# A change to a kernel

A Trainium2 kernel in raw Bass. Each change is traced through the code before it is run; then its result is given, and at the end why.

## The inputs

From the reference program:

~~~python
D_MODEL = 2048
BATCH = 1
SEQ = 256
DEPTH = 1
CONV_CH = 1024
CONV_K = 31
N_HEADS = 8
QK_NOPE = 128
QK_ROPE = 64
V_HEAD = 128
QK_HEAD = QK_NOPE + QK_ROPE
Q_LORA = 768
KV_LORA = 512
ATTN_CH = N_HEADS * V_HEAD
MIX_WIDTH = CONV_CH + ATTN_CH
IN_COLS = 2 * CONV_CH + Q_LORA + KV_LORA + QK_ROPE
ROPE_THETA = 10000.0
Q_BLOCK = 128
D_FF = ((8 * D_MODEL // 3 + 255) // 256) * 256
EPS = 1e-6
HEAD_DIM = 128
N_GDN_HEADS = 8
N_MOBA_HEADS = 8
GDN_WIDTH = N_GDN_HEADS * HEAD_DIM
MOBA_WIDTH = N_MOBA_HEADS * HEAD_DIM
MIX_WIDTH_2 = GDN_WIDTH + MOBA_WIDTH
IN_PROJ_WIDTH = 4 * GDN_WIDTH + 2 * N_GDN_HEADS + 3 * MOBA_WIDTH
GDN_CONV = 4
GDN_CHUNK = 64
MOBA_BLOCK = 256
MOBA_TOPK = 3
MOBA_Q_CHUNK = 64
REL_BUCKETS = 32
REL_MAX_DIST = 128
MEM_LEN = 256
N_XATTN_HEADS = 4
XATTN_WIDTH = N_XATTN_HEADS * HEAD_DIM
D_FF_2 = 5632
FFN_CONV = 3
NEG = -1e30
_drawn_inputs = setup_inputs
def setup_inputs(seed=0):
    out = dict(first_inputs(seed))
    for name, value in second_inputs(seed + 1).items():
        if name != "x":
            out[name + "_2"] = value
    return out
def setup_inputs(seed=0):
    import zlib
    import numpy as np
    out = dict(_drawn_inputs(seed))
    spreads = {}
    factors = {'conv_ln_b': 3.629,
     'mix_norm_g_2': 4.787,
     'gdn_norm_g_2': 8.0,
     'moba_norm_g_2': 23.018,
     'xattn_norm_g_2': 8.0,
     'mem_norm_g_2': 8.0,
     'ffn_norm_g_2': 6.32,
     'ffn_conv_b_2': 22.25,
     'final_norm_g_2': 8.026}
    for name, (base, spread) in spreads.items():
        noise = np.random.default_rng([zlib.crc32(name.encode()), seed]).standard_normal(out[name].shape)
        drawn = base * np.exp(spread * noise) if base else spread * noise
        out[name] = __import__('jax').numpy.asarray(drawn.astype(out[name].dtype))
    for name, factor in factors.items():
        out[name] = (out[name] * factor).astype(out[name].dtype)
    return out
~~~

## The kernel

This version passes the check below. Parts that the changes do not touch are left out, as marked.

~~~python
import math
from contextlib import ExitStack
import numpy as np
import concourse.bass as bass
from concourse import mybir
F32 = mybir.dt.float32
F32R = mybir.dt.float32r
I32 = mybir.dt.int32
ACT = mybir.ActivationFunctionType
ALU = mybir.AluOpType
AX = mybir.AxisListType
P = 128
T = 256
TT = T // P
D = 2048
DC = D // P
# ... lines 17 to 28 left out
W = 512
KC = 4
RAW = 4
HALF = 2
HIS = 4
KB = 1024
# ... lines 35 to 80 left out
        self.tiles = sum(g["tiles"] for g in groups)
# ... lines 82 to 101 left out
def build(nc, A, out):
    with ExitStack() as ctx:
# ... lines 104 to 119 left out
        w_raw = sb("w_raw", [P, RAW, KC, W], F32, a_raw)
        w_lo = sb("w_lo", [P, RAW, KC, W], F32R, a_raw)
        w_hi = sb("w_hi", [P, HIS, HALF, W], F32R, room(HIS * 4 * KB))
        a_ar = room(88 * KB)
        h2 = sb("h2", [P, FC, 2, T], F32R, a_ar)
        ar = sb("ar", [P, 88, T], F32, a_ar)
# ... lines 126 to 145 left out
        MEM = 57
# ... lines 147 to 153 left out
        ZA, ZZ, BA, ZB, VN2 = 0, 0, 32, 33, 49
# ... lines 155 to 169 left out
        xm2 = sb("xm2", [P, DC, 2, T], F32R, a_ar + 24 * KB)
# ... lines 171 to 174 left out
        def w_cols(w, at, width):
            v = w.rearrange("(c p) n -> p c n", p=P)
            return lambda i, k0, kn: [(slice(0, kn), slice(0, width), v[:, k0:k0 + kn, at:at + width])]
        def w_loop(w, at, step=W):
            v = w.rearrange("(c p) n -> p c n", p=P)
            return lambda i, k0, kn: [(slice(0, kn), slice(0, W), v[:, k0:k0 + kn, bass.ds(i * step + at, W)])]
        def w_heads(w, per, h0, n, off, width):
            v = w.rearrange("(c p) (h d) -> p c h d", p=P, d=per)
            return lambda i, k0, kn: [
                (k, slice(0, n * width), v[:, k0 + k, h0:h0 + n, off:off + width]) for k in range(kn)]
        def w_twice(w, at, shift):
            v = w.rearrange("(c p) n -> p c n", p=P)
# ... lines 187 to 194 stand in the diff
            for gr in g.groups:
                if gr["t"] <= j < gr["t"] + gr["tiles"]:
                    return gr, j - gr["t"]
        def gr_parts(g, j):
            return group_of(g, j)[0]["parts"]
        def slot(g, j):
            return (j + g.shift) % RAW
        x2_ = x2
        def x2c(k):
            return x2[:, k]
        def h2c(k):
            return h2[:, k]
        XO2 = DC - XH
        GEMMS = [
            Gemm("conv_in", 1, [group(w_cols(A["w_in"], c, W), 4, kind=kind, banks=2 * n)
                                for n, (c, kind) in enumerate(((0, "tval"), (1024, "tglu"), (512, "tval"), (1536, "tglu")))],
                 x2c, column=0),
            Gemm("latents", 1, [group(w_cols(A["w_in"], 2048, W), 4, out=(ar, Z1 + 16, 0)),
                                group(w_cols(A["w_in"], 2560, W), 4, out=(ar, Z1 + 20, 0)),
                                group(w_cols(A["w_in"], 3072, 320), 4, at=[0, 128, 192], out=(ar, Z1 + 24, 0))],
                 x2c, rs_x),
            Gemm("uq", 1, [group(w_heads(A["w_uq"], 192, h0, n, off, width), 2, 3, out=(ar, Q1 + at, 0), parts=3)
                           for h0, n, off, width, at in ((0, 4, 0, 128, 0), (4, 4, 0, 128, 4), (0, 8, 128, 64, 8))],
                 lambda k: xq1[:, k], rs_x),
            Gemm("ukv", 1, [group(w_heads(A["w_ukv"], 256, h0, 4, 0, 128), 1, out=(ar, K1 + h0, 0), parts=4) for h0 in (4, 0)] +
                           [group(w_heads(A["w_ukv"], 256, h0, 4, 128, 128), 1, out=(ar, VN1 + h0 // 2, H // 2), kind="v", parts=4)
                            for h0 in (4, 0)],
                 lambda k: x2c(6 + k), rs_kv, column=1),
            Gemm("w_out", 1, [group(attn_first(w_cols(A["w_out"], W * c, W), p0), tiles, out=(ar, M1 + 4 * c, 0), kind=kind, p0=p0, banks=2 * c)
                              for p0, tiles, kind, cs in ((0, 2, "part", (0, 1, 2)), (8, 2, "sum", (0, 1, 2)), (0, 4, "sum", (3,)))
                              for c in cs],
                 lambda p: x2c((p + 8) % DC), form="narrow"),
            Gemm("ffn", 11, [group(w_loop(A["w_gate"], 0), 4, kind="tgate", banks=0),
# ... lines 228 to 234 stand in the diff
                             [group(w_cols(A["w_in_2"], 4112 + (4 + k) * W, W), 4, out=(ar, VN2 + 2 * k, H // 2), kind="v") for k in range(2)] +
                             [group(w_cols(A["w_in_2"], 3072 + k * W, W), 4, out=(ar, ZZ + 4 * k, 0)) for k in range(2)],
                 x2c, rs_x, form="narrow", column=3),
            Gemm("w_out_2", 2, [group(w_loop(A["w_out_2"], b * P, 2 * W), 4, out=(xt, 0 + b, 8), kind="add")
                        for b in (0, 4)], x2c),
            Gemm("xkv", 1, [group(w_cols(A["w_xkv_2"], 0, W), 4, out=(ar, XK, 0)),
                           group(w_cols(A["w_xkv_2"], W, W), 4, out=(ar, XVN, XH // 2), kind="v")], lambda k: xm2[:, k], rs_x, column=4),
            Gemm("xq", 1, [group(w_cols(A["w_xq_2"], 0, W), 4, out=(ar, XQ, 0))], x2c, rs_x, form="narrow"),
            Gemm("xo", 1, [group(w_cols(A["w_xo_2"], 512 * n, W), 1, out=(xt, 4 * n, 0), kind="add",
                                 banks=4 + 2 * (n % 2)) for n in range(4)], lambda k: x2c(XO2 + k), form="narrow"),
            Gemm("ffn_2", 11, [group(w_loop(A["w_gate_2"], 0), 4, kind="gate2"),
                               group(w_loop(A["w_up_2"], 0), 4, kind="up")], x2c, rs_x),
            Gemm("down_2", 1, [group(w_cols(A["w_down_2"], W * q, W), 11, kind="fin", banks=2 * (q % 2)) for q in range(4)], h2c),
        ]
        G = {g.name: g for g in GEMMS}
        tiles = prods = ops = groups = hidden = 0
# ... lines 251 to 253 left out
        for n, g in enumerate(GEMMS):
            g.before = GEMMS[n - 1] if n else None
            g.u0, g.p0, g.e0, g.g0, g.f0, g.slot0 = tiles, prods, ops, groups, hidden, list(slots)
# ... lines 257 to 260 left out
            for k, gr in enumerate(g.groups):
                gr["form"] = "swap" if gr["kind"] in ("v", "tok", "fin", "tgate", "tup", "tval", "tglu") else g.form
                gr["t"], gr["e"], gr["n"] = at, 2 * k, k - (3 if g.name == "w_out" else 0)
                if gr["banks"] is None:
                    gr["banks"] = (4 if g.form == "wide" else 2) * side
                    side = 1 - side
                at += gr["tiles"]
                g.per_unit += [len(gr["at"])] * (2 * gr["tiles"])
            assert g.turns == 1 or len(g.groups) % 2 == 0
            g.ops = 2 * len([gr for gr in g.groups if not (gr["kind"] == "tok" and gr is g.groups[-1])]) if g.name != "w_out" else 0
            for gr in g.groups:
                mine = range(gr["banks"], gr["banks"] + (4 if gr["form"] == "wide" else 2))
# ... lines 273 to 289 left out
        w_loaded = [sem(f"w_loaded{s}") for s in range(RAW)]
        w_first = sem("w_first")
        hi_done = sem("hi_done")
        lo_done = sem("lo_done")
        products = sem("products")
# ... lines 295 to 305 left out
        def landed(g, i, j):
            s = slot(g, j)
            n = sum(gr_parts(g, k) for k in range(j + 1) if slot(g, k) == s)
# ... lines 309 to 311 left out
        def used(g, i, u, lag):
# ... lines 313 to 318 left out
            return AHEAD_P + g.p0 + sum(own) - back + i * g.products
        def slot_lag(g, i, j):
            if j >= RAW or not g.before:
                return RAW
            last = g.before if first_turn(i) else g
            return j + last.tiles - max(k for k in range(last.tiles) if slot(last, k) == slot(g, j))
        def load(sp, g):
            def body(i):
                for j in range(g.tiles):
                    gr, jj = group_of(g, j)
                    sp.wait_ge(products, used(g, i, 2 * j, 2 * slot_lag(g, i, j) - 1))
                    if g.name == "conv_in" and j == 0:
                        for k0, done in ((0, w_first), (HALF, w_loaded[slot(g, 0)])):
                            for ks, cs, src in gr["src"](i, k0, HALF):
# ... lines 333 to 360 stand in the diff
            if M == 1:
                return 0, 1, slice(b * P, (b + 1) * P), ps[:, gr["banks"]:gr["banks"] + 1, :]
            n = min(2, M - 2 * b)
            if gr["form"] == "narrow":
                return 2 * b, n, slice(0, T), ps[:, gr["banks"] + b, 0:n * T].rearrange("p (c t) -> p c t", c=n)
            first = gr["banks"] + 2 * b
            return 2 * b, n, slice(0, T), ps[:, first:first + n, :]
        def group_ready(eng, g, i, gr, b):
            last = AHEAD_P + g.p0 + sum(g.per_unit[:2 * (gr["t"] + gr["tiles"]) - 1]) + i * g.products
            eng.wait_ge(products, last + min(2 * b + 2, len(gr["at"])))
        def evicted_by(g, i, gr):
            return g.e0 + gr["e"] + 2 + i * g.ops
        def evict_act(act, g, i, gr):
            e = g.e0 + gr["e"] + i * g.ops
            M = len(gr["at"])
# ... lines 376 to 389 left out
            if gr["kind"] == "tglu":
                yield from glu_act(act, g, gr)
                return
            if gr["kind"] == "tgate":
                yield from tgate_evict_act(act, g, i, gr)
# ... lines 395 to 398 left out
            if gr["form"] == "wide":
                if g.e0 + gr["e"] > 0:
                    act.wait_ge(evicted, e)
                for b in range(2):
                    c, n, h, banks = pair(gr, b)
                    group_ready(act, g, i, gr, b)
                    nc.scalar.activation(half[:, c:c + n, h], banks[:, :, h], ACT.Copy).then_inc(half_out, 1)
            yield
            if g.name in STREAM_STAT:
                name = STREAM_STAT[g.name]
                r, before, parts = STATS[name]
# ... lines 410 to 424 left out
                if name in POST_GAIN:
                    act.wait_ge(squares, squares_before(name) + q + 1)
                    for m in range(M):
                        first = COLUMNS[POST_GAIN[name]][0] + 4 * gr["n"] + m
                        w = cols[:, first + 8 * i:first + 8 * i + 1] if isinstance(i, int) else cols[:, bass.ds(i * 8 + first, 1)]
                        nc.scalar.activation(y[:, m, :], y[:, m, :], ACT.Copy, scale=w).then_inc(geared, 1)
# ... lines 431 to 438 left out
            if gr["kind"] == "up":
# ... lines 440 to 442 left out
                nc.scalar.activation(h2[:, bass.ds(i * 4, 4), 0, :] if not isinstance(i, int) else h2[:, 4 * i:4 * i + 4, 0, :], up[:], ACT.Copy).then_inc(hid_hi, 1)
        def mix_evict(act, g, i, gr):
            r, before, parts = STATS["mix"]
# ... lines 446 to 450 left out
            where, base_c, _ = gr["out"]
            for b in range(2):
                c, n, _, bank = pair(gr, b)
# ... lines 454 to 462 left out
        def evict_dve(dve, g, i, gr):
# ... lines 464 to 490 left out
            M = len(gr["at"])
# ... lines 492 to 499 left out
                    nc.vector.tensor_scalar(where[:, c:c + 2, :].rearrange("p c t -> p (c t)"), ps[:, gr["banks"] + t, :],
                                            rs_col[:, g.column, t:t + 1], None, ALU.mult).then_inc(evicted, 1)
                return
            if gr["form"] == "narrow" and kind == "add":
                _, base_c, step = gr["out"]
                for b in range(2):
                    c, n, _, bank = pair(gr, b)
# ... lines 507 to 520 left out
            if kind == "add":
                _, base_c, step = gr["out"]
                a0 = g.a0 + gr["e"] + i * g.ops
                def add_low(b):
                    c, n, _, banks = pair(gr, b)
                    x = chunk(xt, base_c + c, step, i, n)
                    dve.wait_ge(half_out, h0 + b + 1)
                    nc.vector.tensor_tensor(x, x, banks[:, :, T:2 * T], ALU.add).then_inc(add_half, 1)
                def add_high(b):
                    c, n, _, _ = pair(gr, b)
# ... lines 531 to 546 left out
            if kind == "gate2":
                dve.wait_ge(hid_hi, f)
                dst, whole = (lambda c, n: gate[:, c:c + n, :]), gate[:]
            elif kind == "up":
                dst, whole = (lambda c, n: up[:, c:c + n, :]), up[:]
            else:
                where, base_c, step = gr["out"]
                dst = lambda c, n: chunk(where, base_c + c, step, i, n)
                whole = chunk(where, base_c, step, i, M)
            for b in range(2):
                c, n, h, banks = pair(gr, b)
# ... lines 558 to 593 left out
            elif kind == "up":
# ... lines 595 to 602 left out
                for m in range(4):
                    nc.vector.tensor_tensor(chunk(h2[:, :, 1, :], m, 4, i), up[:, m, :],
                                            chunk(h2[:, :, 0, :], m, 4, i).bitcast(F32),
                                            ALU.subtract).then_inc(hid_lo, 1)
# ... lines 607 to 621 left out
        def chunk(where, first, step, i, n=None):
# ... lines 623 to 629 left out
        FIRST = 3
# ... lines 631 to 633 left out
        def ahead(eng, split, evict, g, between=None, filler=None, last=None):
# ... lines 635 to 644 left out
            split(eng, g, 0, FIRST)
        def turn(eng, split, evict, g, i, steps=None, first=0, filler=None, fill_from=0, at=None):
            for k, gr in enumerate(g.groups):
                if k:
                    steps = evict(eng, g, i, g.groups[k - 1])
                for n in range(2 * gr["tiles"]):
# ... lines 651 to 654 left out
                    if n >= FIRST - 1 and steps:
# ... lines 656 to 663 left out
        def run(eng, split, evict, g, filler=None, fill_from=0, at=None, done=FIRST + 1):
            turn(eng, split, evict, g, 0, None, done, filler, fill_from, at)
# ... lines 666 to 670 left out
        def multiply(pe, g, *stats, between=None, filler=None, at=FIRST + 1, before={}):
            def body(i, first=0, last=g.units):
                for u in range(first, last):
# ... lines 674 to 678 left out
                        hidden_turn_pe(pe, i - 1)
                    gr, j, ks, _ = unit(g, u)
                    n, jj = u - 2 * gr["t"], j - gr["t"]
                    final = n == 2 * gr["tiles"] - 1 and gr["kind"] != "part"
                    pe.wait_ge(lo_done, g.u0 + u + 1 + i * g.units)
                    pe.wait_ge(*g.needs(gr["p0"] + jj * gr["kc"] + ks.stop))
                    if g.name == "w_out" and gr["kind"] == "part" and gr["banks"] == 2 and n == 0:
                        pe.wait_ge(tap1, CV * CONV_K + CC - CV)
                    if n == 0:
                        if not first_turn(i):
# ... lines 689 to 696 stand in the diff
                        pe.wait_ge(u_done, gr["n"] + 1)
                    if gr["form"] == "swap":
                        for t in range(TT):
                            bank = ps[:, gr["banks"] + t, :]
                            if n == 0 and g.name == "conv_in" and gr["banks"] + t == SUM_BANK["x"]:
                                pe.wait_ge(st_var, roots_before("x") + 1)
                            tok = slice(t * P, (t + 1) * P)
                            for k in range(ks.start, ks.stop):
                                nc.tensor.matmul(bank, x(k)[:, 0, tok], w_h(k, slice(0, W)),
                                                 start=(n == 0 and k == 0), stop=False)
                                nc.tensor.matmul(bank, x(k)[:, 1, tok], w_h(k, slice(0, W)), start=False, stop=False)
                                nc.tensor.matmul(bank, x(k)[:, 0, tok], w_l(k, slice(0, W)), start=False,
                                                 stop=(final and k == ks.stop - 1)).then_inc(products, 1)
                        continue
                    for m, c0 in enumerate(gr["at"]):
                        cs = slice(c0, c0 + P)
                        if n == 0 and stats and u > FIRST and first_turn(i) and gr["banks"] + m == SUM_BANK[stats[-1]]:
                            pe.wait_ge(st_var, roots_before(stats[-1]) + 1)
                        if gr["form"] == "wide":
                            bank = ps[:, gr["banks"] + m, :]
                            for k in range(ks.start, ks.stop):
                                nc.tensor.matmul(bank, w_h(k, cs), x(k).rearrange("p a n -> p (a n)"),
                                                 start=(n == 0 and k == 0), stop=False)
                            for k in range(ks.start, ks.stop):
                                ins = nc.tensor.matmul(bank[:, T:2 * T], w_l(k, cs), x(k)[:, 0, :],
                                                       start=False, stop=(final and k == ks.stop - 1))
                        else:
                            out_m = ps[:, gr["banks"] + m // 2, m % 2 * T:(m % 2 + 1) * T]
                            last_m = m % 2 == 1 or m == len(gr["at"]) - 1
                            for k in range(ks.start, ks.stop):
                                nc.tensor.matmul(out_m, w_h(k, cs), x(k)[:, 0, :],
                                                 start=(first and k == 0 and m % 2 == 0), stop=False)
                                nc.tensor.matmul(out_m, w_h(k, cs), x(k)[:, 1, :], start=False, stop=False)
                                ins = nc.tensor.matmul(out_m, w_l(k, cs), x(k)[:, 0, :], start=False,
                                                       stop=(final and k == ks.stop - 1 and last_m))
# ... lines 732 to 770 left out
        STATS = {}
        for name, parts in [("x", 4), ("q", 2), ("kv", 1), ("attn", 2), ("mean", 2), ("ln", 2), ("conv", 2),
                            ("mix", 4), ("ffn", 4), ("ff", 0), ("mix2", 4), ("mem", 4), ("xq", 4),
                            ("ffn2", 4), ("final", 0)]:
            STATS[name] = (len(STATS), sum(p - (n in TAIL) for n, (_, _, p) in STATS.items()), parts)
        PREPS = {}
        for name, n, first in [("x", 16, 0), ("q", 6, 0), ("kv", 4, 6), ("attn", 8, 8), ("conv", 8, 0),
                               ("ffn", 16, 0), ("mix2", 16, 0), ("gdn", 8, 0), ("moba", 8, 8), ("mem", 16, 0),
                               ("xq", 16, 0), ("xo", 4, XO2), ("ffn2", 16, 0)]:
            PREPS[name] = (sum(c for _, c, _ in PREPS.values()), n, first)
        x_hi, x_lo = sem("x_hi"), sem("x_lo")
# ... lines 782 to 817 left out
        def prep_act(act, name, src, gain, ready=None, square=None, after=None, c0=0, count=None):
            off, n, first = PREPS[name]
            x2 = PREP_TO.get(name, x2_)
            if after:
                act.wait_ge(products, AHEAD_P + G[after].p0 + G[after].turns * G[after].products)
# ... lines 823 to 833 left out
        def prep_dve(dve, name, src, gain, square=None, c0=0, count=None):
            off, n, first = PREPS[name]
            x2 = PREP_TO.get(name, x2_)
            for c in range(c0, c0 + (count or n)):
# ... lines 838 to 844 left out
                ins.then_inc(x_lo, 1)
                if square and (c % 4 == 3 or c == n - 1):
                    reduce_dve(dve, square, c // 4, c - c // 4 * 4 + 1)
        def prep_steps_act(act, name, src, gain, ready, after=None, first=None):
# ... lines 849 to 853 left out
        def prep_steps_dve(dve, name, src, gain):
            for c in range(0, DC, 2):
                prep_dve(dve, name, src, gain, name, c, 2)
                yield
        def square_act(act, name, k, src, n, ready=None):
            _, before, _ = STATS[name]
# ... lines 860 to 865 left out
            nc.scalar.activation(sq_buf[k % 2][:, 0:n, :], span(src, 4 * k, n), ACT.Square).then_inc(squares, 1)
        def ready_act(act, name, gain, ready, after, g, between=None):
# ... lines 868 to 881 left out
        def reduce_dve(dve, name, k, n, src=None):
            r, before, _ = STATS[name]
# ... lines 884 to 906 left out
        def sum_pe(pe, *names):
# ... lines 908 to 910 left out
            for name in names:
                _, before, parts = STATS[name]
                pe.wait_ge(summed, before + parts)
# ... lines 914 to 917 left out
        def sum_rows(pe, name):
            r, before, parts = STATS[name]
            pe.wait_ge(st_done, r)
            pe.wait_ge(summed, before + parts - 1)
            for k in range(parts - 1):
                nc.tensor.matmul(sum_out(name), ones[:], ssq[:, k, :], start=(k == 0), stop=False)
        def sum_quarter(pe, name, k):
            r, _, parts = STATS[name]
# ... lines 926 to 933 left out
            ins.then_inc(st_sum if k == parts - 1 else summed, 1)
        def sum_mixed(pe, name):
            r, before, parts = STATS[name]
            pe.wait_ge(st_done, r)
            pe.wait_ge(squares, squares_before(name) + parts)
            for c in range(4):
                nc.tensor.matmul(sum_out(name), ones[:], sq_buf[(parts - 1) % 2][:, c, :], start=(c == 0), stop=False)
            pe.wait_ge(summed, before + parts - 1)
# ... lines 942 to 986 left out
        def tok_turn_pe(pe, p):
            if p == 0:
                pe.wait_ge(evicted, G["down"].e0 + 6)
            elif p > 1:
                pe.wait_ge(x_added, DC + 2 * p - 2)
# ... lines 992 to 1036 left out
        def tup_keep_act(act, i):
            act.wait_ge(hid_turned, i + 1)
            nc.scalar.activation(hidden_out(i, 0), hidden_turned(), ACT.Copy).then_inc(hid_hi, 1)
# ... lines 1040 to 1060 left out
        def fin_keep_act(act):
            for p in range(4 * TT):
                yield
                act.wait_ge(fin_turned, p + 1)
                nc.scalar.activation(fin_x[:, p // 2, p % 2, :], fin_bank(p), ACT.Copy).then_inc(fin_kept, 1)
# ... lines 1066 to 1073 left out
        def fin_evict_dve(dve, g, gr):
# ... lines 1075 to 1079 left out
            for t in range(TT):
# ... lines 1081 to 1083 left out
                nc.vector.tensor_tensor(x, x, ps[:, gr["banks"] + t, :], ALU.add).then_inc(evicted, 1)
# ... lines 1085 to 1108 left out
        def fin_scale_act(act):
            act.wait_ge(st_done, STATS["final"][0] + 1)
            act.wait_ge(fin_geared, 4 * TT)
            for t, q in FIN_ORDER:
                if not fin_mine(t, q):
                    y = fin_piece(t, q)
                    nc.scalar.activation(y, y, ACT.Copy, scale=st_y[:, t:t + 1]).then_inc(fin_act, 1)
        def fin_store(sp):
            done = {True: 0, False: 0}
            for t, q in FIN_ORDER:
                mine = fin_mine(t, q)
                done[mine] += 1
                sp.wait_ge(fin_dve if mine else fin_act, done[mine])
                sp.dma_start(out[:, t, q * W:(q + 1) * W], fin_piece(t, q)).then_inc(out_done, 16)
            sp.wait_ge(out_done, 16 * len(FIN_ORDER))
        attn_sq = sem("attn_sq")
        def sum_attn(pe):
            r, before, _ = STATS["attn"]
# ... lines 1127 to 1134 left out
        def root_act(act, name, n):
            r = STATS[name][0]
            if name == "mean":
                act.wait_ge(st_sum, r + 1)
                nc.scalar.activation(rs_x[:], sum_out(name), ACT.Copy, scale=1.0 / n).then_inc(st_root, 1)
# ... lines 1140 to 1173 left out
        def gain_of(name):
            return lambda c: col(name, c)
# ... lines 1176 to 1182 left out
        rope_o = Milestones(sem("rope_o"), ["qs", "ks", "qc", "kc", "q", "k_even", "k"])
# ... lines 1184 to 1230 left out
        def rope_dve(dve):
# ... lines 1232 to 1235 left out
            rope_o.reach(nc.vector.tensor_tensor(ar[:, 12, :], ps[:, 5, T:2 * T], ar[:, SIN, :], ALU.mult), "ks")
            rope_o.reach(nc.vector.tensor_tensor(q, q, bc(ar[:, COS, :], 4), ALU.mult), "qc")
            rope_o.reach(nc.vector.tensor_tensor(ar[:, 13, :], ps[:, 4, T:2 * T], ar[:, COS, :], ALU.mult), "kc")
            rope_o.wait(dve, "kc")
# ... lines 1240 to 1273 left out
        def glu_keep_act(act, k):
            act.wait_ge(u_turned, k + 1)
            nc.scalar.activation(ar[:, U1 + 4 * k:U1 + 4 * k + 4, :], glu_turned(k), ACT.Copy).then_inc(u_done, 1)
# ... lines 1277 to 1304 left out
        def diag_steps(act):
            act.wait_ge(products, AHEAD_P + G["uq"].p0)
# ... lines 1307 to 1400 left out
        def attn_out(act, a, h):
            n = a.first + h
            act.wait_ge(o_summed, n + 1)
            nc.scalar.activation(ar[:, a.dst + h, :], ps[:, 7, 0:T], ACT.Copy).then_inc(o_kept, 1)
# ... lines 1405 to 1517 left out
        def cross_act(act):
# ... lines 1519 to 1524 left out
            def high(h):
                act.wait_ge(cx_weighed, h + 1)
                nc.scalar.activation(x2[:, XO2 + h, 0, :], ps[:, 4 + h, 0:T], ACT.Copy).then_inc(x_hi, 1)
# ... lines 1528 to 1543 left out
        def cross_dve(dve):
# ... lines 1545 to 1557 left out
            def low(h):
                dve.wait_ge(x_hi, PREPS["xo"][0] + h + 1)
                nc.vector.tensor_tensor(x2[:, XO2 + h, 1, :], ps[:, 4 + h, 0:T], x2[:, XO2 + h, 0, :].bitcast(F32),
                                        ALU.subtract).then_inc(x_lo, 1)
# ... lines 1562 to 1573 left out
        SPREADS = {"l2": 0, "gdn": 8, "moba": 12}
        HN_AT = {"l2": 0, "gdn": 1, "moba": 2}
        HN_SQ = {"l2": 0, "gdn": 2, "moba": 3}
        def headnorm_squares(act, src, sq, r):
            nc.scalar.activation(sq(r), span(src, 8 * r, 8), ACT.Square).then_inc(hn_sq, 1)
# ... lines 1579 to 1584 left out
        def headnorm_pe(pe, name, n, sq, rows):
# ... lines 1586 to 1595 left out
            p0 = SPREADS[name]
            pe.wait_ge(hn_done, k + 1)
            for hp in range(n // 2):
                if hp >= 4:
                    pe.wait_ge(hn_used, p0 + hp - 3)
# ... lines 1601 to 1612 left out
        def headnorm_dve(dve, name, src, n, scale, rows, extra=None):
# ... lines 1614 to 1622 left out
            p0 = SPREADS[name]
            for hp in range(n // 2):
                dve.wait_ge(hn_spread, p0 + hp + 1)
# ... lines 1626 to 1635 left out
        def rel_pool(pool):
            pool.wait_ge(products, AHEAD_P + G["qkv_a"].p0)
# ... lines 1638 to 1645 left out
            pool.dma_start(masks[:], A["masks"]).then_inc(mask_in, 16)
            pool.dma_start(rel_hot[:], A["hot"]).then_inc(rel_in, 16)
            pool.dma_start(rel_neg[:], A["hot_neg"]).then_inc(rel_in, 16)
            pool.dma_start(rel_b[:], A["rel_bias_2"]).then_inc(rel_in, 16)
# ... lines 1650 to 1677 left out
        def idle(n):
            for _ in range(n):
                yield
# ... lines 1681 to 1700 left out
                yield
        def gconv_silu(act, b):
            act.wait_ge(gc_y, b + 1)
            nc.scalar.activation(ar[:, ZA + 4 * b:ZA + 4 * b + 4, :],
                                 ar[:, GC + 4 * (b % 2):GC + 4 + 4 * (b % 2), :], ACT.Silu).then_inc(gc_act, 1)
        def l2_sq(r):
            return ar[:, L2SQ + 8 * r:L2SQ + 8 * r + 8, :]
        def l2_squares(act, r):
            act.wait_ge(gc_act, 2 * r + 2)
            headnorm_squares(act, l2_src, l2_sq, r)
# ... lines 1711 to 1717 stand in the diff
                yield from idle(4)
                yield from gconv_taps(dve, b)
# ... lines 1720 to 1726 stand in the diff
            yield from idle(8)
            gconv_silu(act, 3)
            yield from idle(2)
            l2_squares(act, 0)
            yield from idle(2)
            l2_squares(act, 1)
            yield from idle(4)
        NP = 2 * H
        LV = 7
        def prob(base, t=ar):
# ... lines 1737 to 1773 left out
        gv = Milestones(sem("gdn_dve"), ["ya", "ny", "ab", "m", "sp", "g", "g_nat", "G_row", "nat", "gd", "dt0", "nk", "dt1",
# ... lines 1775 to 1797 left out
        def mixer_dve(dve):
# ... lines 1799 to 1831 left out
            gv.wait(dve, "sp")
# ... lines 1833 to 2250 left out
        def conv_norms_dve(dve):
            r = STATS["mean"][0]
            dve.wait_ge(st_root, r + 1)
            for k, done in enumerate((centered, st_done)):
                v = span(u_src, 4 * k, 4)
                nc.vector.tensor_tensor(v, v, bc(rs_x, 4), ALU.subtract).then_inc(done, 1)
# ... lines 2257 to 2295 left out
        def apply(dve, src, n, first=0):
# ... lines 2297 to 2309 left out
        def _(sp):
            sp.dma_start(cols[:, 0:DC], A["cols"][:, 0:DC]).then_inc(cols_first, 16)
# ... lines 2312 to 2315 left out
        def _(pool):
# ... lines 2317 to 2322 left out
            pool.dma_start(cols[:, DC:NCOL], A["cols"][:, DC:NCOL]).then_inc(cols_loaded, 16)
            pool.dma_start(ident[:], A["ident"]).then_inc(aux_loaded, 16)
            pool.dma_start(pos_i[:], A["positions"].partition_broadcast(P).rearrange("a b t -> a (b t)")).then_inc(aux_loaded, 16)
            pool.dma_start(causal[:], A["causal"]).then_inc(aux_loaded, 16)
            pool.dma_start(rope_m[:], A["rope_m"]).then_inc(aux_loaded, 16)
# ... lines 2328 to 2337 left out
            pool.dma_start(ar[:, MEM:MEM + DC, :], A["mem"]).then_inc(mem_in, 16)
            column_pool(pool, 4, rs_x, "mem")
            pool.wait_ge(products, AHEAD_P + G["down_2"].p0)
            pool.dma_start(fin_gain, A["final_row"].partition_broadcast(P).rearrange("a b n -> a (b n)")).then_inc(fin_gain_in, 16)
# ... lines 2342 to 2359 left out
        og_src, moba_src, mem_src = source(ar, OG), source(ar, O2B), source(ar, MEM)
        l2_src = source(ar, ZA)
        @block.scalar
        def _(act):
# ... lines 2364 to 2387 left out
            def run_(name, filler=None, fill_from=0, stat=None, done=FIRST + 1):
                run(act, split_act, evict_act, G[name], filler, fill_from,
                    stat and (9 if done > FIRST + 1 else FIRST + 2,
                              lambda: [root(act, name) for name in stat]), done)
            for k, (c, last) in enumerate(XP):
                act.dma_start(xt[:, c:last, :], A["xt"][:, c:last, :]).then_inc(xt_loaded[k], 16)
# ... lines 2394 to 2404 left out
            run_("conv_in", first_steps(), 1, ["x"], DC // 2)
# ... lines 2406 to 2409 left out
            run_("latents")
            ahead_("uq", lambda: prep_act(act, "q", q_src, gain_of("q_norm"),
                                          lambda c: (group_out, G["latents"].g0 + 2), "q"))
            prep_act(act, "kv", kv_src, gain_of("kv_norm"), groups_out("latents"), "kv", "latents")
            filler = diag_steps(act)
            run_("uq", filler, stat=["q", "kv"])
            ahead_("ukv")
            run_("ukv", filler)
# ... lines 2418 to 2422 left out
            prep_act(act, "attn", attn_src, gain_of("attn_out"), lambda c: (applied, 1), None, "ukv", 0, 2)
            root(act, "mean")
            prep_act(act, "attn", attn_src, gain_of("attn_out"), lambda c: (applied, 2), None, None, 2, 6)
            filler = conv_norms_act(act)
            next(filler)
            run_("w_out", filler)
            ahead_("ffn")
            root(act, "mix")
            ready_act(act, "ffn", gain_of("pre_ffn"), lambda c: (x_added, c + 1), "w_out", G["ffn"])
            run_("ffn", stat=["ffn"], done=DC // 2)
            ahead_("down")
            act.preload_act_table_set(LN_EXP)
            run_("down")
            ahead_("qkv_a")
            root(act, "ff")
            tok_scale_act(act, 1)
            ready_act(act, "mix2", gain_of("mix2"), lambda c: (x_added, DC + c + 1), "ffn", G["qkv_a"],
                      lambda half: tok_scale_act(act, 2 + half))
            run_("qkv_a", gconv_act(act), 1, stat=["mix2"], done=DC // 2)
            ahead_("mix2b")
            filler = mixer_act(act)
            next(filler)
            run_("mix2b", filler)
            ahead_("w_out_2", filler=filler)
            prep_act(act, "gdn", og_src, lambda c: col("gdn_norm"), lambda c: (applied, 6 + ADDS + 1), None, "mix2b", 0, 4)
            headnorm_root(act, "moba")
            silu_z(act, 1)
            prep_act(act, "gdn", og_src, lambda c: col("gdn_norm"), lambda c: (applied, 6 + ADDS + 2), None, None, 4, 4)
            prep_act(act, "moba", moba_src, lambda c: col("moba_norm"), lambda c: (hn_used, 16))
            run_("w_out_2", prep_steps_act(act, "mem", mem_src, gain_of("mem"), lambda c: (mem_in, 16),
                                           first=(x_lo, PREPS["moba"][0] + PREPS["moba"][1])))
            ahead_("xkv")
            act.preload_act_table_set(LN_EXP)
            filler = prep_steps_act(act, "xq", xs, gain_of("xattn"), banks_out("w_out_2"), "w_out_2")
            run_("xkv", filler, stat=["mem"])
            finish(filler)
            ahead_("xq")
            run_("xq", stat=["xq"])
            ahead_("xo")
            cross_act(act)
            xo_act(act, G["xo"], G["ffn_2"])
            run_("ffn_2", stat=["ffn2"], done=DC // 2)
            ahead_("down_2")
            act.preload_act_table_set(LN_EXP)
            run_("down_2", fin_keep_act(act))
# ... lines 2468 to 2471 left out
        def _(dve):
            def ahead_(name, between=None, filler=None, last=None):
                ahead(dve, split_dve, evict_dve, G[name], between, filler, last)
            def run_(name, filler=None, fill_from=0, stat=None, done=FIRST + 1):
                run(dve, split_dve, evict_dve, G[name], filler, fill_from,
                    stat and (9 if done > FIRST + 1 else FIRST + 2,
                              lambda: refine_dve(dve, *stat)), done)
            def xo_dve(dve, g, f):
                def out(k):
                    finish(evict_dve(dve, g, 0, g.groups[k]))
                def low(c0, n):
                    prep_dve(dve, "ffn2", xs, gain_of("ffn2"), None, c0, n)
                split_dve(dve, g, 0, 0)
                split_dve(dve, g, 0, 1)
                finish(evict_dve(dve, g.before, 0, g.before.groups[-1]))
                cross_dve(dve)
                for u in range(2, 5):
                    split_dve(dve, g, 0, u)
                out(0)
                split_dve(dve, g, 0, 5)
                low(0, 4)
                split_dve(dve, g, 0, 6)
                reduce_dve(dve, "ffn2", 0, 4)
                out(1)
                split_dve(dve, g, 0, 7)
                low(4, 4)
                split_dve(dve, f, 0, 0)
                reduce_dve(dve, "ffn2", 1, 4)
                out(2)
                split_dve(dve, f, 0, 1)
# ... lines 2502 to 2514 left out
            def add_ff(c0, n):
                for c in range(c0, c0 + n):
                    dve.wait_ge(tok_turned, c // 2 + 1 if c < 12 else DC // 2)
# ... lines 2518 to 2551 left out
            run_("latents", filler)
            ahead_("uq", lambda: prep_dve(dve, "q", q_src, gain_of("q_norm"), "q"))
            prep_dve(dve, "kv", kv_src, gain_of("kv_norm"), "kv")
            run_("uq", some(filler, 5), stat=["q", "kv"])
            ahead_("ukv")
            run_("ukv")
# ... lines 2558 to 2567 left out
            prep_dve(dve, "attn", attn_src, gain_of("attn_out"), None, 0, 2)
            apply(dve, attn_src, 6, 2)
            prep_dve(dve, "attn", attn_src, gain_of("attn_out"), None, 2, 6)
            filler = conv_norms_dve(dve)
            next(filler)
            run_("w_out", filler)
# ... lines 2574 to 2578 left out
            run_("ffn", stat=["ffn"], done=DC // 2)
            ahead_("down")
            run_("down")
# ... lines 2582 to 2584 left out
            add_norm(add_ff, "mix2", "mix2", G["qkv_a"])
            run_("qkv_a", gconv_dve(dve), 1, stat=["mix2"], done=DC // 2)
            ahead_("mix2b")
            filler = mixer_dve(dve)
            next(filler)
            run_("mix2b", filler)
            ahead_("w_out_2", filler=filler)
            prep_dve(dve, "gdn", og_src, lambda c: col("gdn_norm"), None, 0, 4)
            hn = headnorm_dve(dve, "moba", moba_src, H, 1 / P, rows_hn)
            next(hn)
            next(hn)
            gated(dve, 1)
            prep_dve(dve, "gdn", og_src, lambda c: col("gdn_norm"), None, 4, 4)
            finish(hn)
            prep_dve(dve, "moba", moba_src, lambda c: col("moba_norm"))
            run_("w_out_2", prep_steps_dve(dve, "mem", mem_src, gain_of("mem")))
            ahead_("xkv")
            filler = prep_steps_dve(dve, "xq", xs, gain_of("xattn"))
            run_("xkv", filler, stat=["mem"])
            finish(filler)
            ahead_("xq")
            run_("xq", stat=["xq"])
            xo_dve(dve, G["xo"], G["ffn_2"])
            run_("ffn_2", stat=["ffn2"], done=DC // 2)
            ahead_("down_2")
            run_("down_2")
            finish(fin_evict_dve(dve, G["down_2"], G["down_2"].groups[-1]))
            refine(dve, "final")
            fin_scale_dve(dve)
        @block.tensor
        def _(pe):
            pe.sem_inc(products, AHEAD_P)
            pe.wait_ge(start_p, 3)
            multiply(pe, G["conv_in"], "x", at=DC // 2, before={18: lambda: glu_turn_pe(pe, 0)})
# ... lines 2619 to 2623 left out
            for _ in range(3):
                next(conv)
            rope_pe(pe)
            for _ in range(5):
# ... lines 2628 to 2634 left out
            multiply(pe, G["ffn"], "ffn", at=DC // 2)
# ... lines 2636 to 2638 left out
            multiply(pe, G["qkv_a"], "mix2", at=DC // 2,
                     before={0: turned(0, 1, 2, 3), 1: turned(4, 5), 2: turned(6, 7)})
            hn = headnorm_pe(pe, "moba", H, moba_sq, rows_hn)
            multiply(pe, G["mix2b"], filler=mixer_pe(pe, hn))
            multiply(pe, G["w_out_2"], between=(2, lambda: finish(hn)))
            multiply(pe, G["xkv"], "mem")
# ... lines 2645 to 2657 left out
def layout(inputs):
# ... lines 2659 to 2671 left out
    parts = {k: _chunks(a[v]) for k, v in vec.items()}
# ... lines 2673 to 2678 left out
    for k, (_, n) in COLUMNS.items():
# ... lines 2680 to 2698 left out
~~~

## The check

Each version is built for the chip and then run in the instruction-level simulator with its race detector on. The run must end, and the outputs must be finite and agree with the reference within bounds. A version can fail by a data race, a semaphore race, a deadlock, NaN or inf, wrong values, a read of memory that it has not written, or a refusal by the build. The simulator fills memory that was never written with NaN and refuses most reads of bytes that still belong to an earlier tile.

## Change 1, to the kernel above

~~~diff
--- before.py
+++ after.py
@@ -187,8 +187,8 @@
             return lambda i, k0, kn: [(slice(0, kn), slice(b, b + n), v[:, k0:k0 + kn, at:at + n])
                                       for b, n in ((0, shift), (shift, P - shift))]
         FULL = [0, 128, 256, 384]
-        def group(src, tiles, kc=KC, at=FULL, out=None, kind="z", parts=1, p0=0, banks=None):
-            return dict(src=src, tiles=tiles, kc=kc, at=at, out=out, kind=kind, parts=parts, p0=p0, banks=banks)
+        def group(src, tiles, kc=KC, at=FULL, out=None, kind="z", parts=1, p0=0, banks=None, fold=1):
+            return dict(fold=fold, src=src, tiles=tiles, kc=kc, at=at, out=out, kind=kind, parts=parts, p0=p0, banks=banks)
         def attn_first(src, p0):
             return lambda i, k0, kn: src(i, (p0 + k0 + 8) % DC, kn)
         def group_of(g, j):
@@ -228,7 +228,7 @@
                              group(w_loop(A["w_up"], 0), 4, kind="tup", banks=2)], x2c, column=2),
             Gemm("down", 1, [group(w_cols(A["w_down"], W * q, W), 11, kind="tok", banks=2 * (q % 2)) for q in range(4)], h2c),
             Gemm("qkv_a", 1, [group(w_cols(A["w_in_2"], W * c, W), 4, out=(ar, ZA + 4 * c, 0)) for c in range(2)] +
-                             [group(w_twice(A["w_in_2"], 4096, 32), 4, at=[0], out=(ar, BA, 0), parts=2)] +
+                             [group(w_twice(A["w_in_2"], 4096, 32), 1, DC, at=[0], out=(ar, BA, 0), parts=2, fold=4)] +
                              [group(w_cols(A["w_in_2"], W * c, W), 4, out=(ar, ZA + 4 * c, 0)) for c in range(2, 6)],
                  x2c, rs_x),
             Gemm("mix2b", 1, [group(w_cols(A["w_in_2"], 4112 + k * W, W), 4, out=(ar, ZB + 4 * k, 0)) for k in (0, 2, 1, 3)] +
@@ -333,28 +333,32 @@
                                 sp.dma_start(w_raw[:, slot(g, 0), k0:k0 + HALF, cs], src).then_inc(done, 16)
                         continue
                     for ks, cs, src in gr["src"](i, jj * gr["kc"], gr["kc"]):
-                        sp.dma_start(w_raw[:, slot(g, j), ks, cs], src).then_inc(w_loaded[slot(g, j)], 16)
+                        sp.dma_start(cells(w_raw, slot(g, j), gr)[:, ks, cs], src).then_inc(w_loaded[slot(g, j)], 16)
             body(0)
             if g.turns > 1:
                 with sp.Fori(1, g.turns) as i:
                     body(i)
+        def cells(whole, k, gr):
+            v = whole[:, k]
+            return v if gr["fold"] == 1 else v.rearrange("p k (f n) -> p (k f) n", f=gr["fold"])
         def unit(g, u):
             gr, _ = group_of(g, u // 2)
-            return gr, u // 2, slice(HALF * (u % 2), HALF if u % 2 == 0 else gr["kc"]), slice(0, gr["at"][-1] + P)
+            n = HALF * gr["fold"]
+            return gr, u // 2, slice(n * (u % 2), n if u % 2 == 0 else gr["kc"]), slice(0, gr["at"][-1] + P)
         def split_act(act, g, i, u):
-            _, j, ks, cs = unit(g, u)
+            gr, j, ks, cs = unit(g, u)
             if g.name == "conv_in" and u == 0:
                 act.wait_ge(w_first, 16)
             elif u % 2 == 0 or g.name == "conv_in" and u == 1:
                 act.wait_ge(w_loaded[slot(g, j)], landed(g, i, j))
             act.wait_ge(products, used(g, i, u, HIS))
-            nc.scalar.activation(w_hi[:, u % HIS, 0:ks.stop - ks.start, cs], w_raw[:, slot(g, j), ks, cs], ACT.Copy)\
+            nc.scalar.activation(cells(w_hi, u % HIS, gr)[:, 0:ks.stop - ks.start, cs], cells(w_raw, slot(g, j), gr)[:, ks, cs], ACT.Copy)\
                 .then_inc(hi_done, 1)
         def split_dve(dve, g, i, u):
-            _, j, ks, cs = unit(g, u)
+            gr, j, ks, cs = unit(g, u)
             dve.wait_ge(hi_done, g.u0 + u + 1 + i * g.units)
-            nc.vector.tensor_tensor(w_lo[:, slot(g, j), ks, cs], w_raw[:, slot(g, j), ks, cs],
-                                    w_hi[:, u % HIS, 0:ks.stop - ks.start, cs].bitcast(F32), ALU.subtract)\
+            nc.vector.tensor_tensor(cells(w_lo, slot(g, j), gr)[:, ks, cs], cells(w_raw, slot(g, j), gr)[:, ks, cs],
+                                    cells(w_hi, u % HIS, gr)[:, 0:ks.stop - ks.start, cs].bitcast(F32), ALU.subtract)\
                 .then_inc(lo_done, 1)
         def pair(gr, b):
             M = len(gr["at"])
@@ -689,8 +693,8 @@
                             pe.wait_ge(evicted, evicted_by(g, i, gr) - g.ops)
                         elif gr["free"]:
                             pe.wait_ge(evicted, gr["free"])
-                    w_h = lambda k, c: w_hi[:, u % HIS, k - ks.start, c]
-                    w_l = lambda k, c: w_lo[:, slot(g, j), k, c]
+                    w_h = lambda k, c: cells(w_hi, u % HIS, gr)[:, k - ks.start, c]
+                    w_l = lambda k, c: cells(w_lo, slot(g, j), gr)[:, k, c]
                     x = lambda k: g.x(gr["p0"] + jj * gr["kc"] + k)
                     first = n == 0 and not (g.name == "w_out" and gr["p0"])
                     if n == 0 and g.name == "latents" and gr["n"] < 2:
@@ -1711,7 +1715,7 @@
         def gconv_dve(dve):
             yield from idle(4)
             yield from gconv_taps(dve, 0)
-            yield from idle(8)
+            yield from idle(2)
             yield from gconv_taps(dve, 1)
             yield from idle(4)
             for b in range(2, 5):
@@ -1720,7 +1724,7 @@
         def gconv_act(act):
             yield from idle(8)
             gconv_silu(act, 0)
-            yield from idle(12)
+            yield from idle(6)
             gconv_silu(act, 1)
             yield from idle(12)
             gconv_silu(act, 2)
~~~

### Trace

1. Hunks in order.
- `group` gains `fold=1`, stored in the dict.
- `qkv_a`'s BA group goes from 4 tiles of 4 chunks to 1 tile of `DC` = 16 chunks, with `fold=4`.
- `load` writes through `cells(w_raw, ...)`. `unit` scales its half by `fold`. `split_act` and `split_dve` read and write w_raw, w_hi and w_lo through `cells`.
- `w_h` and `w_l` in `multiply` read through `cells`.
- `gconv_dve` idles 2 instead of 8, and `gconv_act` idles 6 instead of 12.

2. `group`: every caller passes the new field by default except BA. In BA the positional arguments are `tiles=1, kc=DC`. `at=[0]` and `parts=2` stay. Nothing printed builds such a dict elsewhere.

3. Do the shapes of `cells` fit? A slot of w_raw is [128, 4, 512]. With f=4, `"p k (f n) -> p (k f) n"` gives [128, 16, 128]. The k step is 512 and the f step 128, so the merged dim has one step of 128 and 16 counts, which is legal. A slot of w_hi is [128, 2, 512], which becomes [128, 8, 128]. Dim 0 is still the partition, as the Trainium skill's SBUF page requires. For `fold == 1` the result is `whole[:, k]`, indexed as before; the integer `k` from `w_heads` still indexes dim 1.

4. Are all bytes of the folded tile written before they are read? `for ks, cs, src in gr["src"](i, jj * gr["kc"], gr["kc"])` runs with k0=0 and kn=16. `w_twice` gives cells 0:16, columns 0:32 and then 32:128. Together they cover all 16 x 128 values, in two DMAs matching `parts=2`. `landed` sums `gr_parts` over tiles of the same slot, so it counts 2 for this tile.

5. `unit` for BA: n = 2*4 = 8. The even unit takes cells 0:8 and the odd one 8:16, with columns 0:128. The ACT copy writes 8 cells of w_hi, and DVE writes the same 8 cells of w_lo. For fold 1, n = 2, as before; `uq` with kc=3 keeps 0:2 and 2:3.

6. Does the product cover the whole contraction? `x = lambda k: g.x(gr["p0"] + jj * gr["kc"] + k)` runs k from 0 to 15 with jj=0, so all 16 chunks are used. `start=(n == 0 and k == 0)` marks one first matmul, and `final` is n == 1. `g.needs` is asked for 8 and then 16, both within 16 chunks. `w_h` subtracts `ks.start`, so unit 1 reads cells 0 to 7. `per_unit` becomes [1, 1] for BA, and the wide form counts one product per m. The arithmetic holds.

7. Does the filler timing still match? BA had 8 units and now has 2, a loss of 6 ticks. `idle(8)` to `idle(2)` and `idle(12)` to `idle(6)` take out the same 6. Most of `gconv_taps` and part of `turn` are left out. The condition `n >= FIRST - 1` (n >= 2) never holds in a group of 2 units, so the previous group's eviction must be finished by the unprinted lines; `ukv` also runs one-tile groups through `run_`. Nothing printed shows a fault.

8. Tile totals. `qkv_a` had 7 groups of 4, or 28 tiles and 56 units. It now has 24 + 1 = 25 tiles and 50 units. The BA units are u = 16 and 17, and the last group's are u = 42 to 49. Which rings depend on the total? The raw slot is `(j + g.shift) % RAW`, with a shift per GEMM. `slot_lag` searches the previous GEMM for the last tile in the same slot. So w_raw and w_lo allow for an odd number of tiles, as far as printed.

9. The w_hi ring is indexed `u % HIS` with HIS = 4 and u local to the GEMM, with no shift. Does the next GEMM continue the ring? With 56 units, the last four were 52, 53, 54, 55 in slots 0, 1, 2, 3, and unit 0 of `mix2b` came back to slot 0, four units after 52. With 50 units the last four are 46, 47, 48, 49 in slots 2, 3, 0, 1. Unit 0 of `mix2b` takes slot 0, last held by unit 48, only two units back. Unit 1 takes slot 1, last held by unit 49.

10. Which wait guards that write? In `split_act`, `act.wait_ge(products, used(g, i, u, HIS))`. Part of `used` is left out, but its return is `AHEAD_P + g.p0 + sum(own) - back`, with a fixed lag of 4. At u=0, a lag of 4 asks for everything up to four units back, that is `g.p0` less the products of the last three units. Unit 46 is then done, and 47, 48 and 49 may be pending. With four products per unit there, the threshold lies 12 below `mix2b`'s p0. Unit 48's matmuls still have to read `w_hi[:, 0]`. At u=1 only unit 47 is waited for, while slot 1 holds 49. From u=2 the ring is safe again: slot 2 belongs to 46, and the wait covers 48.

11. Could another wait close it?
- The w_loaded wait comes from `load`. With slot lag 4 it passes `2 * 4 - 1` = 7, which covers the tile four back, tile 21 (units 42 and 43). That is earlier still.
- ACT's own queue order does not say that hi(48) was read. DVE's subtraction for unit 48 reads `w_hi[:, 0]` after `hi_done`, and nothing makes ACT wait for that read either; normally the products of four units back imply it.
- An eviction of `qkv_a`'s last group ahead of the split of unit 0 would order it, because `group_ready` waits for its last unit. The body of `ahead` is partly left out. It ends in `split(eng, g, 0, FIRST)`, and the counterpart `xo_dve` issues `split_dve(dve, g, 0, 0)` and unit 1 before `finish(evict_dve(dve, g.before, ...))`. So the splits of units 0 to 2 very probably precede that eviction.

12. Has any other GEMM such a remainder? `latents` has 24 units, `uq` 12, `ukv` 8, `w_out` 32, `down` 88, `xkv` 16, `xq` 8: all multiples of 4. In the kernel before, the local index was therefore always aligned. The new `qkv_a` is the only GEMM with 50, and 50 % 4 = 2.

13. What does the schedule do? ACT normally runs up to the limit of its wait. When the products of unit 46 finish, PE begins 47 and ACT may copy `mix2b`'s first half tile into slot 0 while unit 48 there is unread by PE. That gives an unordered write against reads, and values too would be spoiled in the last ZA group. No cyclic wait arises, since the threshold is lower than what is needed.

14. Weighing: shapes, DMA coverage, product counts and idles agree. The fault is the w_hi reuse from `qkv_a` to `mix2b`, caused by an odd tile count. It shows first as unordered access to SBUF between ACT's write and the PE and DVE reads; wrong values would come later. The remaining doubt lies in the unprinted parts of `used` and `ahead`. The forecast is a data race.

Verdict before the run: it fails with a data race (chance of passing: 10 in 100).

### Result

The version failed with a data race.

~~~text
RaceCondition: Single-core race (core 0)
WRITE(w_hi_54) without proper synchronization with prior op READ(w_hi_54) which is DVE instruction #1036, but this WRITE is only synchronized with DVE instructions through #1026.
Prior Instruction I-5109 : DVE TensorTensor wait:S[hi_done]>=421 out=[dt.float32r@w_lo_53_set+4096:[[8192, 128], [1, 1024]]] in=[dt.float32@w_raw_52_set+4096:[[8192, 128], [1, 1024]], dt.float32@w_hi_54_set:[[4096, 128], [1, 1024]]] op=AluOpType.subtract  update:S[lo_done]++1
Current Instruction I-2207 : ACT Activation wait:S[products]>=1694 out=[dt.float32r@w_hi_54_set:[[4096, 128], [1, 1024]]] in=[dt.float32@w_raw_52_set+6144:[[8192, 128], [1, 1024]], 0, 1, 0] func=ActivationFunctionType.Copy  update:S[hi_done]++1
~~~

## Trying a fix

Steps 9 to 11 found this. Prior `hi_done` 421 is `qkv_a` unit 48 (`u0` 372), DVE reading `w_hi` slot 0; current ACT, at `products` 1694, is `mix2b` unit 0. Slot choice must continue across GEMMs: add `g.u0` at all three uses, keeping the folded tile.

~~~diff
--- before.py
+++ after.py
@@ -353,5 +353,5 @@
                 act.wait_ge(w_loaded[slot(g, j)], landed(g, i, j))
             act.wait_ge(products, used(g, i, u, HIS))
-            nc.scalar.activation(cells(w_hi, u % HIS, gr)[:, 0:ks.stop - ks.start, cs], cells(w_raw, slot(g, j), gr)[:, ks, cs], ACT.Copy)\
+            nc.scalar.activation(cells(w_hi, (g.u0 + u) % HIS, gr)[:, 0:ks.stop - ks.start, cs], cells(w_raw, slot(g, j), gr)[:, ks, cs], ACT.Copy)\
                 .then_inc(hi_done, 1)
         def split_dve(dve, g, i, u):
@@ -359,5 +359,5 @@
             dve.wait_ge(hi_done, g.u0 + u + 1 + i * g.units)
             nc.vector.tensor_tensor(cells(w_lo, slot(g, j), gr)[:, ks, cs], cells(w_raw, slot(g, j), gr)[:, ks, cs],
-                                    cells(w_hi, u % HIS, gr)[:, 0:ks.stop - ks.start, cs].bitcast(F32), ALU.subtract)\
+                                    cells(w_hi, (g.u0 + u) % HIS, gr)[:, 0:ks.stop - ks.start, cs].bitcast(F32), ALU.subtract)\
                 .then_inc(lo_done, 1)
         def pair(gr, b):
@@ -694,5 +694,5 @@
                         elif gr["free"]:
                             pe.wait_ge(evicted, gr["free"])
-                    w_h = lambda k, c: cells(w_hi, u % HIS, gr)[:, k - ks.start, c]
+                    w_h = lambda k, c: cells(w_hi, (g.u0 + u) % HIS, gr)[:, k - ks.start, c]
                     w_l = lambda k, c: cells(w_lo, slot(g, j), gr)[:, k, c]
                     x = lambda k: g.x(gr["p0"] + jj * gr["kc"] + k)
~~~

`mix2b` has `u0` 422, so its unit 0 takes slot 2, last used by unit 46, which the lag of four covers. Units 1 to 3 follow 47 to 49. GEMMs with several turns have 16 units a turn, so leaving `i` out keeps the ring aligned. Later GEMMs all shift by two slots. The risk is left-out code that names a `w_hi` slot, or a second fault in the later filler or eviction order; both look unlikely. Chance of passing: 88 in 100.

The patched version passed the check.

The pass confirms that the w_hi ring now carries on across the GEMM boundaries with the folded single tile kept; the patched version was not run on a chip. It cures the fault, adds no wait and gives up no part of the change. "Slot choice must continue across GEMMs" is too strong: a longer wait at the boundary would also do. No other printed place needs mending.

## Why change 1 failed

The deciding rule comes from the code: with a ring index that restarts in each GEMM, a lag of HIS units reaches the last holder of a slot in the preceding GEMM only if the unit counts are multiples of HIS. Before the change `qkv_a` had 56 units, so unit 0 of `mix2b` followed unit 52, exactly four back. A chip would be exposed too: the Trainium skill's architecture page says engines synchronize only through semaphores. Not run on a chip.

The trace in hindsight. Steps 9 and 10 decided it and hold: 50 % 4 = 2, slot 0 held by unit 48, the wait covering only unit 46. Step 11 named the DVE subtraction of unit 48, which is the read in the message. Its guess that the splits "very probably precede that eviction", and step 10's reading of `used`, rested on left-out lines; the failing run settles that no unprinted wait orders this write against that read. Step 7 rested on left-out lines as well; the patched version passed with the shortened idles in place, which bears it out for this check. The wrong values foreseen in step 13 were not shown by a run.

To carry over. When a change alters how many units a GEMM streams through a ring indexed by a local counter, check that the new count is still a multiple of the ring's depth, or that the ring index or the reuse wait carries the remainder into the next GEMM.
